# A change to a kernel

A Trainium2 kernel in raw Bass. Each change is traced through the code before it is run; then its result is given, and at the end why.

## The inputs

From the reference program:

~~~python
D_MODEL = 1024
BATCH = 1
SEQ = 512
DEPTH = 1
DA_HEADS = 4
DA_HEAD_DIM = 128
DA_V_DIM = 2 * DA_HEAD_DIM
DA_COLS = DA_HEADS * DA_V_DIM
MLA_HEADS = 8
MLA_NOPE_DIM = 128
MLA_ROPE_DIM = 64
MLA_QK_DIM = MLA_NOPE_DIM + MLA_ROPE_DIM
MLA_V_DIM = 128
MLA_Q_RANK = 384
MLA_KV_RANK = 256
MLA_COLS = MLA_HEADS * MLA_V_DIM
ROPE_THETA = 10000.0
REL_BUCKETS = 32
REL_MAX_DISTANCE = 128
PEER_HEADS = 8
PEER_N_KEYS = 128
PEER_N_EXPERTS = PEER_N_KEYS * PEER_N_KEYS
PEER_KEY_DIM = 256
PEER_HALF = PEER_KEY_DIM // 2
PEER_TOPK = 16
N_BRANCHES = 2
Q_BLOCK = 128
TOKEN_BLOCK = 128
EPS = 1e-6
DA_Q_COLS = DA_HEADS * 2 * DA_HEAD_DIM
DA_K_COLS = DA_HEADS * 2 * DA_HEAD_DIM
DA_V_COLS = DA_HEADS * DA_V_DIM
GATE_COLS = N_BRANCHES * D_MODEL
IN_SPLITS = (DA_Q_COLS, DA_K_COLS, DA_V_COLS, MLA_Q_RANK, MLA_KV_RANK, MLA_ROPE_DIM, GATE_COLS)
IN_COLS = DA_Q_COLS + DA_K_COLS + DA_V_COLS + MLA_Q_RANK + MLA_KV_RANK + MLA_ROPE_DIM + GATE_COLS
~~~

The reference program's inputs, by name, type and shape:

~~~text
x: float32 [1, 512, 1024]
w_in: float32 [1, 1024, 5824]
attn_norm: float32 [1, 1024]
da_q_norm: float32 [1, 128]
da_k_norm: float32 [1, 128]
da_lambda_q1: float32 [1, 128]
da_lambda_k1: float32 [1, 128]
da_lambda_q2: float32 [1, 128]
da_lambda_k2: float32 [1, 128]
da_out_norm: float32 [1, 256]
da_proj: float32 [1, 1024, 1024]
mla_q_latent_norm: float32 [1, 384]
mla_w_uq: float32 [1, 384, 1536]
mla_kv_latent_norm: float32 [1, 256]
mla_w_ukv: float32 [1, 256, 2048]
mla_q_norm: float32 [1, 192]
mla_k_norm: float32 [1, 192]
mla_proj: float32 [1, 1024, 1024]
w_out: float32 [1, 1024, 1024]
rel_bias: float32 [32, 4]
ffn_norm: float32 [1, 1024]
peer_w_query: float32 [1, 1024, 2048]
peer_sub_keys: float32 [1, 8, 2, 128, 128]
peer_u: float32 [1, 16384, 1024]
peer_v: float32 [1, 16384, 1024]
~~~

## The kernel

This version passes the check below. Parts that the changes do not touch are left out, as marked.

~~~python
from contextlib import ExitStack
import concourse.bass as bass
from concourse import mybir
F32 = mybir.dt.float32
F32R = mybir.dt.float32r
U32 = mybir.dt.uint32
ALU = mybir.AluOpType
ACT = mybir.ActivationFunctionType
AX_X = mybir.AxisListType.X
P = 128
D = 1024
DC = D // P
# ... lines 13 to 16 left out
DA_HEADS, DA_DIM, DA_V = 4, 128, 256
MLA_HEADS, NOPE, ROPE, MLA_V = 8, 128, 64, 128
Q_RANK, KV_RANK = 384, 256
LAM_INIT = 0.8 - 0.6
KEYS, TOPK, PEER_HEADS = 128, 16, 8
HK = PEER_HEADS * TOPK
QA, KA, VA, CQ, CKV, KR, GATES, IN_TILES = 0, 8, 16, 24, 27, 29, 30, 46
MEANS = {"d": (D, 0, P), "da": (DA_DIM, 0, P), "cq": (Q_RANK, 0, P), "ckv": (KV_RANK, 0, P), "ya": (DA_V, 0, P),
         "mla": (NOPE + ROPE, 0, P), "mla_even": (NOPE + ROPE, 0, ROPE), "mla_odd": (NOPE + ROPE, ROPE, P)}
G_ATTN, G_FFN, G_DAQ, G_DAK, G_DAOUT, G_QLAT, G_KVLAT, G_MQN, G_MQR, G_MKN, G_MKR, G_LAM, G_COLS = (
    0, 8, 16, 17, 18, 20, 23, 25, 26, 27, 28, 29, 33)
BIAS_LEN = 640
# ... lines 29 to 35 left out
class Scope:
    def __init__(self, nc, name):
        self.nc, self.name, self.stack, self.sems = nc, name, ExitStack(), []
# ... lines 39 to 47 left out
    def sem(self, name):
        self.sems.append(self.nc.alloc_semaphore(f"{self.name}_{name}"))
        return self.sems[-1]
class Chain:
    def __init__(self, eng, sem):
        self.eng, self.sem, self.n = eng, sem, 0
    def __call__(self, ins):
        self.n += 1
        ins.then_inc(self.sem, 1)
        self.eng.wait_ge(self.sem, self.n)
# ... lines 58 to 68 left out
def wait_all(eng, waits):
    for sem, value in waits:
        eng.wait_ge(sem, value)
# ... lines 72 to 74 left out
    def vector(self, dve, k):
        pass
    def scalar(self, act, k):
        pass
    def gpsimd(self, pool, k):
        pass
class Range:
    def __init__(self, slots, outs, chunks, c0, dest, d0, ready=None):
        self.slots, self.outs, self.chunks, self.c0, self.dest, self.d0, self.ready = (
            slots, outs, chunks, c0, dest, d0, ready)
class Stream:
    def __init__(self, s, nc, weights, base, act, ranges, slots):
        self.nc, self.weights, self.base, self.act, self.slots = nc, weights, base, act, slots
        self.raw = s.sb("raw", [P, slots, D])
        self.half = [[s.sb(f"half{b}{h}", [P, D], F32R) for h in range(2)] for b in range(2)]
        self.acc = [s.ps(f"acc{b}", [P, T]) for b in range(2)]
        self.raw_in = [s.sem(f"raw_in{b}") for b in range(slots)]
        self.hi_done, self.lo_done, self.mm_done, self.out_done, self.opened = (
            s.sem(x) for x in ("hi_done", "lo_done", "mm_done", "out_done", "opened"))
# ... lines 94 to 104 left out
    def width(self, n):
        r = self.range_of(n)
        return r.outs * r.chunks * P
    def sync(self, sp):
        def load(n, r, lap):
            width = self.width(n) if isinstance(n, int) else D
            sp.wait_ge(self.lo_done, n + 1)
            sp.wait_ge(self.opened, 1)
            sp.dma_start(self.raw[:, r, 0:width],
                         self.weights[bass.ds(n + self.base, 1)].rearrange("o p f -> p (o f)")[:, 0:width]
                         ).then_inc(self.raw_in[r], 16)
        for r in self.ranges:
            if r.outs * r.chunks == DC:
                each(sp, r.n0, r.n0 + r.slots, self.slots, load)
            else:
                for n in range(r.n0, r.n0 + r.slots):
                    load(n, n % self.slots, n // self.slots)
    def round_weights(self, a, n, r, lap, width):
# ... lines 123 to 132 stand in the diff
                i = (n - rng.n0) * rng.outs + j
                par = (rng.m0 + (r - rng.n0) * rng.outs + j) % 2
                a.wait_ge(self.mm_done, i + (rng.m0 + 1))
                self.nc.scalar.activation(rng.dest[:, bass.ds(i + rng.d0, 1), :].rearrange("p o t -> p (o t)"),
                                          self.acc[par][:], ACT.Copy).then_inc(self.out_done, 1)
            if not isinstance(n, int) or n + 2 < self.count:
# ... lines 139 to 159 stand in the diff
            for j in range(rng.outs):
                par = (rng.m0 + (r - rng.n0) * rng.outs + j) % 2
                pe.wait_ge(self.out_done, (n - rng.n0) * rng.outs + (rng.m0 + j + 1))
                for c in range(rng.chunks):
                    if first and j == 0 and rng.ready:
                        pe.wait_ge(*rng.ready(c))
                    at = (j * rng.chunks + c) * P
# ... lines 167 to 171 left out
        if start == rng.n0:
            body(start, start % self.slots, start // self.slots, first=True)
            start += 1
        self.run(pe, start, end, body)
    def run(self, eng, start, end, body):
        whole = end - 2 if end - start > 2 * self.slots else end
        if end - start > 2 * self.slots:
            each(eng, start, whole, self.slots, body)
# ... lines 180 to 185 stand in the diff
    def at(self, k):
        start, end = k if isinstance(k, tuple) else (k, k + 1)
# ... lines 188 to 211 stand in the diff
                part.tensor(pe, k)
        @block.vector
        def _(dve):
            for part, k in order:
# ... lines 216 to 223 stand in the diff
    keyed = [((i + 0.5) / len(x), n, i, step) for n, x in enumerate(lists) for i, step in enumerate(x)]
    return [step for _, _, _, step in sorted(keyed, key=lambda t: t[:3])]
class Roots(Part):
    def __init__(self, s, nc, name, squares, runs, consts, bank, ring=2, common=None, sq=None):
        self.nc, self.squares, self.runs, self.consts, self.ring, self.common = (
            nc, squares, runs, consts, ring, common)
        self.columns = sum(len(x[2]) for x in squares)
        self.groups = sum(r[1] for r in runs)
        self.sums = bank[:, 0:self.columns * TB].rearrange("p (c b) -> p c b", b=TB)
        self.sq = sq if sq is not None else s.sb(f"{name}_sq", [P, ring, T])
        self.inv = s.sb(f"{name}_inv", [P, self.groups, TB])
        self.squared, self.summed, self.meaned, self.rooted, self.inverted, self.inner = (
            s.sem(f"{name}_{x}") for x in ("squared", "summed", "meaned", "rooted", "inverted", "inner"))
        self.col0, n = [], 0
        for x in squares:
# ... lines 239 to 245 stand in the diff
        return self.inverted, 1
    def scalar(self, act, k):
        nc = self.nc
        if k == "root":
            act.wait_ge(self.meaned, 1)
# ... lines 251 to 264 stand in the diff
            for b in range(TB):
                last = self.nc.tensor.matmul(self.sums[:, self.col0[k] + j, b:b + 1],
                                             self.sq[:, k % self.ring, b * P:(b + 1) * P],
                                             self.consts["over"][:, column:column + 1], start=True, stop=True)
        last.then_inc(self.summed, 1)
    def vector(self, dve, k):
        nc = self.nc
        if k != "root":
            return
        dve.wait_ge(self.summed, len(self.squares))
# ... lines 275 to 282 left out
        if self.common:
            start, end, col = self.common
# ... lines 285 to 289 left out
        dve.sem_inc(self.meaned, 1)
        dve.wait_ge(self.rooted, 1)
        nc.vector.reciprocal(self.inv[:], self.inv[:]).then_inc(self.inverted, 1)
class Apply(Part):
    def __init__(self, s, nc, name, groups, roots, consts, banks, split=None, free=(), tmp=None):
        self.nc, self.groups, self.roots, self.consts, self.banks, self.split, self.free = (
            nc, groups, roots, consts, banks, split, free)
        self.tmp = (tmp if tmp is not None else s.sb(f"{name}_tmp", [P, 2, T])) if split else None
        self.spread, self.scaled = s.sem(f"{name}_spread"), s.sem(f"{name}_scaled")
        if split:
            self.hi, self.lo = s.sem(f"{name}_hi"), s.sem(f"{name}_lo")
        self.first, n = [0], 0
        for _, outs in groups:
            n += len(outs)
            self.first.append(n)
    def steps(self, start=0, end=None):
        return [(self, k) for k in range(start, len(self.groups) if end is None else end)]
# ... lines 307 to 310 left out
    def tensor(self, pe, k):
        if k == 0:
            wait_all(pe, [self.roots.done()])
# ... lines 314 to 321 left out
    def vector(self, dve, k):
        nc = self.nc
        bank = self.banks[k % len(self.banks)]
        dve.wait_ge(self.spread, k + 1)
        for m, (tile, gain, dest) in enumerate(self.groups[k][1], start=self.first[k]):
            p0 = first_partition(tile)
            if self.split:
                if m >= 2:
                    dve.wait_ge(self.lo, m - 1)
                dest = self.tmp[:, m % 2, :]
            nc.vector.scalar_tensor_tensor(dest, tile, gain, bank[p0:p0 + tile.shape[0], :], ALU.mult, ALU.mult
                                           ).then_inc(self.scaled, 1)
    def scalar(self, act, k):
        if not self.split:
            return
        if k == 0:
            wait_all(act, self.free)
        for m, (_, _, chunk) in enumerate(self.groups[k][1], start=self.first[k]):
            act.wait_ge(self.scaled, m + 1)
            self.nc.scalar.activation(self.split[0][:, chunk, :], self.tmp[:, m % 2, :], ACT.Copy
                                      ).then_inc(self.hi, 1)
    def gpsimd(self, pool, k):
        if not self.split:
            return
        for m, (_, _, chunk) in enumerate(self.groups[k][1], start=self.first[k]):
            pool.wait_ge(self.hi, m + 1)
            self.nc.gpsimd.tensor_tensor(self.split[1][:, chunk, :], self.tmp[:, m % 2, :],
                                         self.split[0][:, chunk, :].bitcast(F32), ALU.subtract).then_inc(self.lo, 1)
class Attention(Part):
    def __init__(self, s, nc, blocks, consts, maps, vtiles, ps_s, ps_t, ps_o, neglam=None, factors_ready=(),
# ... lines 352 to 361 left out
        self.scored, self.maxed, self.exped, self.weighted, self.turned, self.turned_out, self.valued, self.stored, \
            self.inner = (s.sem(x) for x in ("scored", "maxed", "exped", "weighted", "turned", "turned_out",
                                             "valued", "stored", "inner"))
        self.chain = None
    def steps(self):
        return [(self, k) for k in range(len(self.blocks) + 3)]
    def tensor(self, pe, st):
        nc, N = self.nc, len(self.blocks)
        if st < N:
            n = st
            qb, pairs, _, _, _, _, ready = self.blocks[n]
# ... lines 373 to 461 left out
            nc.scalar.activation(self.blocks[n][5], self.ps_o[:, 0:self.vtiles * P].rearrange(
                "p (v q) -> p v q", v=self.vtiles), ACT.Copy).then_inc(self.stored, 1)
class Turn(Part):
# ... lines 465 to 472 stand in the diff
        tile, ready = self.tiles[n]
        wait_all(pe, ready)
        if n >= 2:
# ... lines 476 to 480 left out
    def scalar(self, act, n):
        act.wait_ge(self.turned, n + 1)
        self.nc.scalar.activation(self.tiles[n][0], self.banks[n % 2][:], ACT.Copy).then_inc(self.stored, 1)
class Rotate(Part):
    def __init__(self, s, nc, tiles, consts, bank):
        self.nc, self.tiles, self.consts, self.bank = nc, tiles, consts, bank
        self.turned = s.sb("rot_turned", [P, T])
        self.swapped, self.used, self.inner, self.rotated = (
            s.sem(f"rot_{x}") for x in ("swapped", "used", "inner", "rotated"))
        self.chain = None
    def steps(self):
        return [(self, k) for k in range(len(self.tiles))]
# ... lines 493 to 501 left out
    def vector(self, dve, n):
        nc, tile = self.nc, self.tiles[n][0]
        if self.chain is None:
            self.chain = Chain(dve, self.inner)
        dve.wait_ge(self.swapped, n + 1)
        if n >= 1:
            dve.wait_ge(self.rotated, n)
        nc.vector.tensor_tensor(self.turned[:], self.bank[:], self.consts["sin"][:], ALU.mult).then_inc(self.used, 1)
        self.chain(nc.vector.tensor_tensor(tile, tile, self.consts["cos"][:], ALU.mult))
        dve.wait_ge(self.used, n + 1)
        nc.vector.tensor_tensor(tile, tile, self.turned[:], ALU.add).then_inc(self.rotated, 1)
class Split(Part):
    def __init__(self, s, nc, name, tiles, act, free=()):
        self.nc, self.tiles, self.act, self.free = nc, tiles, act, free
        self.hi, self.lo = s.sem(f"{name}_hi"), s.sem(f"{name}_lo")
    def steps(self):
        return [(self, k) for k in range(len(self.tiles))]
    def chunk(self, c):
        return self.lo, c + 1
    def scalar(self, act, c):
        tile, ready = self.tiles[c]
        if c == 0:
            wait_all(act, self.free)
        wait_all(act, ready)
        self.nc.scalar.activation(self.act[0][:, c, :], tile, ACT.Copy).then_inc(self.hi, 1)
    def gpsimd(self, pool, c):
        pool.wait_ge(self.hi, c + 1)
        self.nc.gpsimd.tensor_tensor(self.act[1][:, c, :], self.tiles[c][0], self.act[0][:, c, :].bitcast(F32),
                                     ALU.subtract).then_inc(self.lo, 1)
class HandOver(Part):
    def __init__(self, *waits):
        self.waits = waits
    def tensor(self, pe, k):
        wait_all(pe, self.waits)
class Sigmoids(Part):
    def __init__(self, s, nc, gates):
        self.nc, self.gates = nc, gates.rearrange("p (g c) t -> p g c t", g=2)
        self.gated = s.sem("gated")
    def done(self, c):
        return self.gated, c + 1
    def scalar(self, act, c):
        g = self.gates[:, :, c, :]
        self.nc.scalar.activation(g, g, ACT.Sigmoid).then_inc(self.gated, 1)
class Merge(Part):
    def __init__(self, s, nc, ya, yb, gates, gated, yb_landed):
        self.nc, self.ya, self.yb, self.gates, self.gated, self.landed = nc, ya, yb, gates, gated, yb_landed
        self.inner, self.merged = s.sem("mg_inner"), s.sem("mg_merged")
    def done(self, c):
        return self.merged, c + 1
    def vector(self, dve, c):
        nc, ya, yb = self.nc, self.ya[:, c, :], self.yb[:, c, :]
        wait_all(dve, [self.gated(c)])
        nc.vector.tensor_tensor(ya, ya, self.gates[:, c, :], ALU.mult).then_inc(self.inner, 1)
        wait_all(dve, [self.landed(c)])
        nc.vector.tensor_tensor(yb, yb, self.gates[:, DC + c, :], ALU.mult).then_inc(self.inner, 1)
        dve.wait_ge(self.inner, 2 * c + 2)
        nc.vector.tensor_tensor(ya, ya, yb, ALU.add).then_inc(self.merged, 1)
class Residual(Part):
    def __init__(self, s, nc, x_dram, x2, projected, landed, x2_dram):
        self.nc, self.x_dram, self.x2, self.projected, self.landed, self.x2_dram = (
            nc, x_dram, x2, projected, landed, x2_dram)
        self.x_in, self.added, self.stored = s.sem("x_in"), s.sem("added"), s.sem("stored")
    def done(self, c):
        return self.added, c + 1
    def vector(self, dve, c):
        if c in ("load", "stored"):
            return
        dve.wait_ge(self.x_in, 16 * DC)
        wait_all(dve, [self.landed(c)])
        self.nc.vector.tensor_tensor(self.x2[:, c, :], self.x2[:, c, :], self.projected[:, c, :], ALU.add
                                     ).then_inc(self.added, 1)
    def scalar(self, act, c):
        if c == "load":
            for k in range(DC):
                act.dma_start(self.x2[:, k, :], self.x_dram[k]).then_inc(self.x_in, 16)
        elif c == "stored":
            act.wait_ge(self.stored, 16 * DC)
        else:
            act.wait_ge(self.added, c + 1)
            act.dma_start(self.x2_dram[c], self.x2[:, c, :]).then_inc(self.stored, 16)
class Tables(Part):
    def __init__(self, s, nc, dram, consts, bias, neglam, gains_in, row, banks):
        self.nc, self.dram, self.consts, self.bias, self.neglam, self.gains_in, self.row, self.banks = (
            nc, dram, consts, bias, neglam, gains_in, row, banks)
# ... lines 586 to 590 left out
        (self.filled, self.rel_in, self.wide, self.rowed, self.row_out, self.skewed, self.inner, self.lam_mm,
         self.lam_exp, self.prodd, self.bias_mm) = (
            s.sem(f"tb_{x}") for x in ("filled", "rel_in", "wide", "rowed", "row_out", "skewed", "inner", "lam_mm",
                                       "lam_exp", "prodd", "bias_mm"))
    def done(self):
        return self.skewed, 16 * DA_HEADS
    def gpsimd(self, pool, k):
        nc = self.nc
        if k == 0:
            nc.gpsimd.memset(self.relb[32:33, :], NEG).then_inc(self.filled, 1)
            pool.dma_start(self.relb[0:32, :], self.dram["rel_bias"][:, :]).then_inc(self.rel_in, 16)
            pool.dma_start(self.onehot[:], self.dram["onehot"][:, :]).then_inc(self.rel_in, 16)
        elif k == 1:
            pool.wait_ge(self.rowed, DA_HEADS + 1)
            pool.dma_start(self.dram["skew"].rearrange("h (q n) -> q h n", n=BIAS_LEN), self.row[:]
                           ).then_inc(self.row_out, 16)
        elif k == 2:
            pool.wait_ge(self.row_out, 16)
            for h in range(DA_HEADS):
                src = self.dram["skew"][h, P - 1:P - 1 + P * (BIAS_LEN - 1)]
                pool.dma_start(self.bias[:, h, :], src.rearrange("(q n) -> q n", n=BIAS_LEN - 1)[:, 0:T]
                               ).then_inc(self.skewed, 16)
    def vector(self, dve, k):
        if k > 0:
            return
        nc, g = self.nc, self.consts["gains"]
        chain = Chain(dve, self.inner)
        dve.wait_ge(self.filled, 1)
        dve.wait_ge(self.rel_in, 32)
        for h in range(DA_HEADS):
            nc.vector.tensor_copy(self.relw[:, h, :], self.relb[:, h:h + 1].to_broadcast([33, P])
                                  ).then_inc(self.wide, 1)
        wait_all(dve, [self.gains_in])
# ... lines 624 to 630 left out
            chain(nc.vector.tensor_scalar(g[:, kg:kg + 1], g[:, kg:kg + 1], g[:, qg:qg + 1], scale, ALU.mult,
                                          ALU.mult))
        dve.wait_ge(self.lam_exp, 1)
        chain(nc.vector.tensor_tensor(self.neglam[:], self.lam[:, 1:2], self.lam[:, 0:1], ALU.subtract))
        chain(nc.vector.tensor_scalar(self.neglam[:], self.neglam[:], -LAM_INIT, None, ALU.add))
    def tensor(self, pe, k):
        if k > 0:
            return
        nc = self.nc
        pe.wait_ge(self.wide, DA_HEADS)
        for h in range(DA_HEADS):
            nc.tensor.matmul(self.banks[h][:], self.relw[:, h, :], self.onehot[:, 0:T], start=True, stop=True
                             ).then_inc(self.bias_mm, 1)
# ... lines 644 to 647 left out
        last.then_inc(self.bias_mm, 1)
        pe.wait_ge(self.prodd, 2)
        pe.wait_ge(self.rowed, 2)
        nc.tensor.matmul(self.banks[1][:, 0:2], self.consts["ones"][:], self.prod[:], start=True, stop=True
                         ).then_inc(self.lam_mm, 1)
    def scalar(self, act, k):
        if k > 0:
            return
        nc = self.nc
        for h in range(DA_HEADS):
            act.wait_ge(self.bias_mm, h + 1)
            nc.scalar.activation(self.row[:, h, 0:T], self.banks[h][:], ACT.Copy).then_inc(self.rowed, 1)
        act.wait_ge(self.bias_mm, DA_HEADS + 1)
        nc.scalar.activation(self.row[:, :, T:BIAS_LEN], self.banks[0][:].rearrange("p (h n) -> p h n", n=P),
                             ACT.Copy).then_inc(self.rowed, 1)
        act.wait_ge(self.lam_mm, 1)
        nc.scalar.activation(self.lam[:], self.banks[1][:, 0:2], ACT.Exp).then_inc(self.lam_exp, 1)
CHUNK = 32
JG = 4
def first_layer(nc, query, dram, consts, act, spilled, gates):
    H, K = PEER_HEADS, TOPK
# ... lines 669 to 675 left out
    with Scope(nc, "fl") as s:
# ... lines 677 to 679 left out
        keys = s.sb("keys", [P, 2 * H, KEYS])
# ... lines 681 to 699 left out
        u_in = [s.sem(f"u_in{r}") for r in range(4)]
        spill_out = [s.sem(f"spill_out{b}") for b in range(2)]
        grid_out = [s.sem(f"grid_out{b}") for b in range(2)]
        u_hi, u_lo, a_done, gelued, opened = (s.sem(x) for x in ("u_hi", "u_lo", "a_done", "gelued", "opened"))
        keys_in, scored, score_out, inner, shifted, exped, picked, turned, pick_out = (
            s.sem(x) for x in ("keys_in", "scored", "score_out", "inner", "shifted", "exped", "picked", "turned",
                               "pick_out"))
        rows_i, rows_j, quad_done, quad_out = (s.sem(x) for x in ("rows_i", "rows_j", "quad_done", "quad_out"))
# ... lines 708 to 731 left out
        with nc.Block() as block:
            @block.sync
            def _(sp):
                sp.dma_start(keys[:], dram["keys"].rearrange("p (g n) -> p g n", n=KEYS)).then_inc(keys_in, 16)
                def load(n, r):
                    sp.wait_ge(u_lo, n + 1)
                    sp.wait_ge(opened, 1)
                    sp.dma_start(u_raw[:, r, :], dram["u"][bass.ds(n, 1)].rearrange("o p f -> p (o f)")
                                 ).then_inc(u_in[r], 16)
                def store(n, r):
                    sp.wait_ge(gelued, n + 3)
                    sp.wait_ge(opened, 1)
# ... lines 744 to 750 left out
                def store_chunk(tb, chunk, slot):
                    sp.wait_ge(quad_out, chunk * (CHUNK // QUAD) + (CHUNK // QUAD + 2))
                    sp.wait_ge(opened, 1)
# ... lines 754 to 769 left out
                for b in range(2):
                    sp.wait_ge(spill_out[b], 16 * KEYS // 2 + 16)
                    sp.wait_ge(grid_out[b], 16 * (T // CHUNK // 2) + 16)
            @block.gpsimd
            def _(pool):
                for count, free in ((u_lo, 4), (a_done, 2), (gelued, 2), (quad_done, 2), (quad_out, 2)):
                    pool.sem_inc(count, free)
# ... lines 777 to 780 left out
                def rest(n, r, lap):
                    pool.wait_ge(u_hi, n + 1)
                    nc.gpsimd.tensor_tensor(u[r % 2][1][:], u_raw[:, r, :], u[r % 2][0][:].bitcast(F32), ALU.subtract
                                            ).then_inc(u_lo, 1)
                each(pool, 0, KEYS, 4, rest)
            @block.tensor
            def _(pe):
# ... lines 788 to 821 left out
            def _(a):
# ... lines 823 to 860 left out
            def _(dve):
# ... lines 862 to 865 left out
                def sync():
                    dve.wait_ge(inner, count[0])
# ... lines 868 to 935 left out
def second_layer(nc, dram, spilled, gates, x2_dram, out):
    U = 2 * JG
    with Scope(nc, "sl") as s:
# ... lines 939 to 947 left out
        gel_in = [s.sem(f"gel_in{r}") for r in range(4)]
        gate_in = [s.sem(f"gate_in{b}") for b in range(2)]
        v_hi, v_lo, w_done, w_hi, w_lo, b_done, opened, added, stored, x2_in = (
            s.sem(x) for x in ("v_hi", "v_lo", "w_done", "w_hi", "w_lo", "b_done", "opened", "added", "stored",
                               "x2_in"))
        with nc.Block() as block:
            @block.sync
            def _(sp):
                def load(buffer, source, n, free, count, landed):
                    sp.wait_ge(free, count)
                    sp.wait_ge(opened, 1)
                    sp.dma_start(buffer, source[bass.ds(n, 1)].rearrange("o p f -> p (o f)")).then_inc(landed, 16)
# ... lines 960 to 968 left out
                for c in range(DC):
                    sp.dma_start(total[:, c, :], x2_dram[c]).then_inc(x2_in, 16)
                for c in range(DC):
                    sp.wait_ge(added, c + 1)
                    sp.dma_start(out[c], total[:, c, :]).then_inc(stored, 16)
                sp.wait_ge(stored, 16 * DC)
            @block.scalar
            def _(a):
                a.sem_inc(b_done, 2)
                def one_j(n, k, lap):
                    a.wait_ge(v_in[k % 4], lap * 32 + (16 * (k // 4) + 16))
                    a.wait_ge(b_done, n + 1)
                    nc.scalar.activation(v[k % 2][0][:], v_raw[:, k % 4, :], ACT.Copy).then_inc(v_hi, 1)
                    a.wait_ge(w_done, n + (U + 1))
                    nc.scalar.activation(w[k % 2][0][:], weighted[:, k % 2, :], ACT.Copy).then_inc(w_hi, 1)
                each(a, 0, KEYS, U, one_j)
            @block.vector
            def _(dve):
                dve.sem_inc(w_done, U)
                dve.sem_inc(v_lo, 4)
                dve.sem_inc(opened, 1)
                dve.sem_inc(w_lo, 2)
# ... lines 991 to 1005 left out
                def body(n, k, lap):
# ... lines 1007 to 1014 left out
                for c in range(DC):
                    dve.wait_ge(b_done, KEYS + 2)
                    nc.vector.tensor_tensor(total[:, c, :], total[:, c, :], ps[c][:], ALU.add).then_inc(added, 1)
            @block.tensor
            def _(pe):
# ... lines 1020 to 1033 left out
def program(nc, dram, out):
    USED_SEMAPHORES.clear()
    dram["skew"] = nc.dram_tensor("skew", [DA_HEADS, P * BIAS_LEN], F32).ap()
    gates = nc.dram_tensor("gates", [KEYS // JG, P, T // CHUNK, JG * CHUNK], F32).ap()
    spilled = nc.dram_tensor("spilled", [KEYS, P, T], F32).ap()
    x2_dram = nc.dram_tensor("x2", [DC, P, T], F32).ap()
    with Scope(nc, "all") as s:
# ... lines 1041 to 1047 left out
        with Scope(nc, "mix") as m:
# ... lines 1049 to 1053 left out
            with Scope(nc, "ltn") as a:
                extra = a.sb("extra", [P, 12, T])
                latent(nc, dram, consts, act, gain, wide, more, tile, extra)
                merge_and_query(nc, dram, consts, act, gain, wide, more, extra, x2_dram)
        recycle_semaphores(nc)
        first_layer(nc, wide, dram, consts, act, spilled, gates)
        second_layer(nc, dram, spilled, gates, x2_dram, out)
def differential(nc, dram, consts, bias, neglam, act, gain, wide, more, tile):
    with Scope(nc, "df") as s:
        lead = Range(16, 1, DC, 0, wide, 0)
        rest = Range(KR + 1 - 16, 1, DC, 0, more, 0)
        gate = Range(IN_TILES - GATES, 1, DC, 0, more, GATES - 16)
        stream = Stream(s, nc, dram["w"], 0, act, [lead, rest, gate], 4)
        ps_s = [[s.ps(f"s{b}{m}", [P, T]) for m in range(2)] for b in range(2)]
        ps_t, ps_o = s.ps("t", [P, T]), s.ps("o", [P, T])
        gains_in, consts_in, filled, x_in = (s.sem(x) for x in ("gains_in", "consts_in", "filled", "x_in"))
        xT = more[:, CQ - 16:CQ - 16 + DC, :]
        row = more[:, GATES - 16 + 4:GATES - 16 + 9, :].rearrange("p a t -> p (a t)").rearrange(
            "p (h n) -> p h n", n=BIAS_LEN)
        sq, tmp = s.sb("sq", [P, 2, T]), s.sb("tmp", [P, 2, T])
        x_roots = Roots(s, nc, "nx", [(xT[:, c, :], [(x_in, 16 * (c + 1))], ["d"])
                                      for c in range(DC)], [(0, 1, DC)], consts, ps_s[0][0], sq=sq)
        x_norm = Apply(s, nc, "ax", [(0, [(xT[:, c, :], gain(G_ATTN + c), c) for c in range(DC)])], x_roots,
                       consts, [ps_s[0][1]], split=act, tmp=tmp)
        lead.ready = x_norm.chunk
        tables = Tables(s, nc, dram, consts, bias, neglam, (gains_in, 16), row, [ps_s[1][0], ps_s[1][1], ps_t, ps_o])
        roots = Roots(s, nc, "nqk", [(tile(n), [stream.landed(lead, n)], ["da"])
                                     for n in range(QA, VA)], [(0, 16, 1)], consts, ps_s[0][0], sq=sq)
        keys = Apply(s, nc, "ak", [(n, [(tile(n), gain(G_DAK), tile(n))]) for n in range(KA, VA)], roots, consts,
                     [ps_s[0][1], ps_s[1][0]])
        lat_roots = Roots(s, nc, "nl", [(tile(n), [stream.landed(rest, n - 16)], ["cq" if n < CKV else "ckv"]) for n in range(CQ, KR)],
                          [(0, 1, CKV - CQ), (CKV - CQ, 1, KR - CKV)], consts, ps_s[1][1], sq=sq)
        lat = Apply(s, nc, "al", [(0, [(tile(CQ + c), gain(G_QLAT + c), tile(CQ + c)) for c in range(CKV - CQ)]),
                                  (1, [(tile(CKV + c), gain(G_KVLAT + c), tile(CKV + c)) for c in range(KR - CKV)])],
                    lat_roots, consts, [ps_s[0][1], ps_s[1][0]])
        turn = Turn(s, nc, "tv", [(tile(VA + n), [stream.landed(rest, n)]) for n in range(CQ - VA)],
                    consts, [ps_t, ps_o])
        blocks = []
        for h in range(DA_HEADS):
            for qb in range(TB):
                blocks.append((qb, [[(tile(QA + 2 * h + k), tile(KA + 2 * h + k))] for k in range(2)],
                               [roots.inv[:, 2 * h + k, qb:qb + 1] for k in range(2)],
                               bias[:, h, :], [tile(VA + 2 * h + k) for k in range(2)],
                               wide[:, 2 * h:2 * h + 2, qb * P:(qb + 1) * P], [lat.done()]))
        attend = Attention(s, nc, blocks, consts, 2, 2, ps_s, ps_t, ps_o, neglam[:, 0:1],
                           factors_ready=[roots.done(), tables.done()], values_ready=[turn.done()])
        t_lead, t_rest, t_gate = Tiles(stream, lead), Tiles(stream, rest), Tiles(stream, gate)
        def sync(sp):
            for c in range(DC):
                sp.dma_start(xT[:, c, :], dram["xT"][c]).then_inc(x_in, 16)
            sp.dma_start(consts["gains"][:], dram["gains"][:, :]).then_inc(gains_in, 16)
            for name in ("ident", "iota"):
                sp.dma_start(consts[name][:], dram[name][:, :]).then_inc(consts_in, 16)
        class Fill(Part):
            def gpsimd(self, pool, k):
                if k == 0:
                    nc.gpsimd.memset(consts["ones"][:], 1.0).then_inc(filled, 1)
                    nc.gpsimd.memset(consts["eps"][:], EPS).then_inc(filled, 1)
                    nc.gpsimd.memset(consts["over"][:], 0.0).then_inc(filled, 1)
                    pool.wait_ge(filled, 3)
                    for n, (width, p0, p1) in enumerate(MEANS.values()):
                        nc.gpsimd.memset(consts["over"][p0:p1, n:n + 1], 1.0 / width).then_inc(filled, 1)
                        pool.wait_ge(filled, 4 + n)
            def tensor(self, pe, k):
                pe.wait_ge(filled, 3 + len(MEANS))
                if k == 1:
                    pe.wait_ge(consts_in, 32)
            def scalar(self, a, k):
                a.wait_ge(filled, 3 + len(MEANS))
            def vector(self, dve, k):
# ... lines 1124 to 1134 stand in the diff
                order.append((t_gate, k + 2))
        phase(nc, order, stream, sync)
def latent(nc, dram, consts, act, gain, wide, more, tile, extra):
    with Scope(nc, "la") as s:
        perm, cos, sin, mask = (s.sb(n, [P, w]) for n, w in (("perm", P), ("cos", T), ("sin", T), ("mask", T)))
        consts = dict(consts, perm=perm, cos=cos, sin=sin, mask=mask)
        consts_in = s.sem("consts_in")
# ... lines 1142 to 1144 left out
        r_qr = Range(2, 2, Q_RANK // P, 0, extra, 8)
# ... lines 1146 to 1149 left out
        stream = Stream(s, nc, dram["w"], IN_TILES, act, [r_qr, r_qn, r_v, r_kn, r_da], 2)
        lat = Split(s, nc, "sl", [(tile(CQ + c), []) for c in range(KR - CQ)], act)
        r_qr.ready = lat.chunk
# ... lines 1153 to 1155 left out
        half = lambda h: slice(ROPE * (h % 2), ROPE * (h % 2) + ROPE)
# ... lines 1157 to 1162 left out
        squares = [(tile(n), [], ["ya"]) for n in range(2 * DA_HEADS)]
# ... lines 1164 to 1171 left out
        roots = Roots(s, nc, "r", squares, [(0, DA_HEADS, 2), (c_q, MLA_HEADS, 2), (c_k, MLA_HEADS, 1)], consts,
                      ps_n, common=(K0, K0 + MLA_HEADS, c_k + MLA_HEADS))
        keys = Apply(s, nc, "ak", [(K0 + h, [(kn(h), gain(G_MKN), kn(h)), (kr(h), g_of(G_MKR, h), kr_out(h))])
                                   for h in range(MLA_HEADS)], roots, consts, [ps_b])
        turn = Turn(s, nc, "tw", [(more[:, h, :], [stream.landed(r_v, h)]) for h in range(MLA_HEADS)], consts,
# ... lines 1177 to 1186 left out
        attend = Attention(s, nc, blocks, consts, 1, 1, ps_s, ps_t, ps_o, factors_ready=[roots.done()],
                           values_ready=[turn.done()])
        def sync(sp):
            for name, t in (("perm", perm), ("cos", cos), ("sin", sin), ("mask", mask)):
                sp.dma_start(t[:], dram[name][:, :]).then_inc(consts_in, 16)
        class ConstsIn(Part):
            def tensor(self, pe, k):
                pe.wait_ge(consts_in, 64)
            def vector(self, dve, k):
# ... lines 1196 to 1202 stand in the diff
        order += weave(turn.steps(), roots.sum_steps(n_q)) + roots.root_step()
        da, steps = t(r_da), attend.steps()
        order += keys.steps(0, 2) + ya.steps(0, 1)
        for k, step in enumerate(steps):
            order.append(step)
            if k % 2 == 0:
                order += ya.steps(k // 2 + 1, k // 2 + 2) if k // 2 + 1 < DA_HEADS else []
            if k % TB == 1:
                order += keys.steps(k // TB + 2, k // TB + 3) if k // TB + 2 < MLA_HEADS else []
# ... lines 1212 to 1215 left out
def merge_and_query(nc, dram, consts, act, gain, wide, more, extra, x2_dram):
    with Scope(nc, "mq") as s:
        x2 = more[:, 0:DC, :]
        r_mla = Range(DC, 1, DC, 0, extra, 0)
        r_out = Range(DC, 1, DC, 0, extra, 0)
        r_q = Range(2 * PEER_HEADS, 1, DC, 0, wide, 0)
        stream = Stream(s, nc, dram["w"], IN_TILES + 18, act, [r_mla, r_out, r_q], 4)
        yb = Split(s, nc, "syb", [(extra[:, c, :], []) for c in range(DC)], act)
# ... lines 1224 to 1226 left out
        merge = Merge(s, nc, wide, extra, gates, sig.done, lambda c: stream.landed(r_mla, c))
        merged = Split(s, nc, "sm", [(wide[:, c, :], [merge.done(c)]) for c in range(DC)], act,
                       free=[stream.used(r_mla)])
        r_out.ready = merged.chunk
        add = Residual(s, nc, dram["xT"], x2, extra, lambda c: stream.landed(r_out, c), x2_dram)
        roots = Roots(s, nc, "nx2", [(x2[:, c, :], [add.done(c)], ["d"]) for c in range(DC)],
                      [(0, 1, DC)], consts, s.ps("n", [P, T]))
# ... lines 1234 to 1246 stand in the diff
    import numpy as np
    c = {"ident": np.eye(P, dtype=np.float32)}
    c["iota"] = np.tile(np.arange(KEYS, dtype=np.float32), (P, 1))
# ... lines 1250 to 1269 left out
def kernel(**inputs):
# ... lines 1271 to 1274 left out
    def tiles(w):
# ... lines 1276 to 1312 left out
    arrays, dram = {}, {}
    for name, x in data.items():
        arrays[f"in_{name}"] = x
        dram[name] = nc.dram_tensor(f"in_{name}", x.shape, F32, kind="ExternalInput").ap()
# ... lines 1317 to 1320 left out
~~~

## The check

Each version is built for the chip and then run in the instruction-level simulator with its race detector on. The run must end, and the outputs must be finite and agree with the reference within bounds. A version can fail by a data race, a semaphore race, a deadlock, NaN or inf, wrong values, a read of memory that it has not written, or a refusal by the build. The simulator fills memory that was never written with NaN and refuses most reads of bytes that still belong to an earlier tile. The race detector takes semaphore waits and drains, with what follows from them, as order. Queue order serves between TensorE's matmuls and transposes, except in the row-tile case below; on another engine it does not order a compute instruction's write after an earlier compute instruction's read, whatever the distance. It also counts as data races, when nothing orders them, two engines on one PSUM bank and 32-partition quadrant, reads included; two matmuls from different row tiles of one tiling mode into one bank and quadrant; and two Pool instructions in which different Q7 cores both read or both write the same 16 partitions, the cores being counted from each operand's start partition. A wait on an engine's compute instruction covers its earlier compute instructions. Most reads of SBUF or PSUM bytes last written under another tensor's name are refused, padding included.

## Change 1, to the kernel above

~~~diff
--- before.py
+++ after.py
@@ -123,10 +123,6 @@
         a.wait_ge(self.raw_in[r], lap * 16 + 16)
         self.nc.scalar.activation(self.half[r % 2][0][:, 0:width], self.raw[:, r, 0:width], ACT.Copy
                                   ).then_inc(self.hi_done, 1)
-    def open_scalar(self, a):
-        a.sem_inc(self.out_done, 2)
-        for n in range(2):
-            self.round_weights(a, n, n % self.slots, n // self.slots, self.width(n))
     def scalar(self, a, rng, start, end):
         def body(n, r, lap):
             for j in range(rng.outs):
@@ -139,21 +135,16 @@
                 self.round_weights(a, n + 2, (r + 2) % self.slots, lap + (r + 2) // self.slots,
                                    self.width(n + 2) if isinstance(n, int) else D)
         self.run(a, start, end, body)
-    def rest(self, pool, n, r, width):
-        pool.wait_ge(self.hi_done, n + 1)
-        self.nc.gpsimd.tensor_tensor(self.half[r % 2][1][:, 0:width], self.raw[:, r, 0:width],
+    def rest(self, dve, n, r, width):
+        dve.wait_ge(self.hi_done, n + 1)
+        self.nc.vector.tensor_tensor(self.half[r % 2][1][:, 0:width], self.raw[:, r, 0:width],
                                      self.half[r % 2][0][:, 0:width].bitcast(F32), ALU.subtract
                                      ).then_inc(self.lo_done, 1)
-    def open_gpsimd(self, pool):
-        pool.sem_inc(self.lo_done, self.slots)
-        pool.sem_inc(self.opened, 1)
-        for n in range(2):
-            self.rest(pool, n, n % self.slots, self.width(n))
-    def gpsimd(self, pool, rng, start, end):
+    def vector(self, dve, rng, start, end):
         def body(n, r, lap):
             if not isinstance(n, int) or n + 2 < self.count:
-                self.rest(pool, n + 2, (r + 2) % self.slots, self.width(n + 2) if isinstance(n, int) else D)
-        self.run(pool, start, end, body)
+                self.rest(dve, n + 2, (r + 2) % self.slots, self.width(n + 2) if isinstance(n, int) else D)
+        self.run(dve, start, end, body)
     def tensor(self, pe, rng, start, end):
         def body(n, r, lap, first=False):
             pe.wait_ge(self.lo_done, n + (self.slots + 1))
@@ -180,6 +171,15 @@
             start = whole
         for n in range(start, end):
             body(n, n % self.slots, n // self.slots)
+class Opening(Part):
+    def __init__(self, stream):
+        self.stream = stream
+    def steps(self):
+        return [(self, n) for n in range(2)]
+    def scalar(self, act, n):
+        self.stream.round_weights(act, n, n, 0, self.stream.width(n))
+    def vector(self, dve, n):
+        self.stream.rest(dve, n, n, self.stream.width(n))
 class Tiles(Part):
     def __init__(self, stream, rng):
         self.stream, self.rng = stream, rng
@@ -188,24 +188,24 @@
         return self.rng, self.rng.n0 + start, self.rng.n0 + end
     def tensor(self, pe, k):
         self.stream.tensor(pe, *self.at(k))
-    def gpsimd(self, pool, k):
-        self.stream.gpsimd(pool, *self.at(k))
+    def vector(self, dve, k):
+        self.stream.vector(dve, *self.at(k))
     def scalar(self, act, k):
         self.stream.scalar(act, *self.at(k))
-def phase(nc, order, stream=None, sync=None):
+def phase(nc, order, stream, sync=None):
     with nc.Block() as block:
         @block.sync
         def _(sp):
             if sync:
                 sync(sp)
-            if stream:
-                stream.sync(sp)
+            stream.sync(sp)
         @block.gpsimd
-        def _(p):
-            if stream:
-                stream.open_gpsimd(p)
+        def _(pool):
+            pool.sem_inc(stream.lo_done, stream.slots)
+            pool.sem_inc(stream.out_done, 2)
+            pool.sem_inc(stream.opened, 1)
             for part, k in order:
-                part.gpsimd(p, k)
+                part.gpsimd(pool, k)
         @block.tensor
         def _(pe):
             for part, k in order:
@@ -216,8 +216,6 @@
                 part.vector(dve, k)
         @block.scalar
         def _(act):
-            if stream:
-                stream.open_scalar(act)
             for part, k in order:
                 part.scalar(act, k)
 def weave(*lists):
@@ -239,7 +237,7 @@
             self.col0.append(n)
             n += len(x[2])
     def sum_steps(self, start=0, end=None):
-        return [(self, k) for k in range(start, len(self.squares) if end is None else end)]
+        return [(self, k) for k in range(start, len(self.squares) + 1 if end is None else end)]
     def root_step(self):
         return [(self, "root")]
     def done(self):
@@ -251,14 +249,17 @@
             nc.scalar.activation(self.inv[:], self.inv[:], ACT.Sqrt, bias=self.consts["eps"][:, 0:1]
                                  ).then_inc(self.rooted, 1)
             return
+        if k == len(self.squares):
+            return
         tile, waits, _ = self.squares[k]
         wait_all(act, waits)
         if k >= self.ring:
             act.wait_ge(self.summed, k - self.ring + 1)
         nc.scalar.activation(self.sq[:, k % self.ring, :], tile, ACT.Square).then_inc(self.squared, 1)
     def tensor(self, pe, k):
-        if k == "root":
+        if k in ("root", 0):
             return
+        k -= 1
         pe.wait_ge(self.squared, k + 1)
         for j, name in enumerate(self.squares[k][2]):
             column = list(MEANS).index(name)
@@ -465,8 +466,8 @@
     def __init__(self, s, nc, name, tiles, consts, banks):
         self.nc, self.tiles, self.consts, self.banks = nc, tiles, consts, banks
         self.turned, self.stored = s.sem(f"{name}_turned"), s.sem(f"{name}_stored")
-    def steps(self):
-        return [(self, k) for k in range(len(self.tiles))]
+    def steps(self, start=0, end=None):
+        return [(self, k) for k in range(start, len(self.tiles) if end is None else end)]
     def done(self):
         return self.stored, len(self.tiles)
     def tensor(self, pe, n):
@@ -1124,11 +1125,13 @@
                 if k == 1:
                     dve.wait_ge(gains_in, 16)
         fill = Fill()
-        order = [(fill, 0), (tables, 0)] + x_roots.sum_steps() + x_roots.root_step() + [(fill, 1)] + x_norm.steps()
-        order += [(tables, 1), (tables, 2), (t_lead, (0, 16))]
-        order += weave(roots.sum_steps() + roots.root_step() + keys.steps(), [(t_rest, k) for k in range(rest.slots)])
-        order += weave(lat_roots.sum_steps() + lat_roots.root_step() + lat.steps(), turn.steps(),
-                       [(t_gate, k) for k in range(2)])
+        order = [(fill, 0)] + x_roots.sum_steps() + Opening(stream).steps() + x_roots.root_step()
+        order += [(fill, 1)] + x_norm.steps() + [(t_lead, (0, 2)), (tables, 0), (t_lead, (2, 4)), (tables, 1)]
+        order += [(tables, 2), (t_lead, (4, 16))]
+        order += weave(roots.sum_steps(), [(t_rest, k) for k in range(8)]) + roots.root_step()
+        order += [(t_rest, 8)] + weave(keys.steps(), turn.steps(0, 6), [(t_rest, k) for k in range(9, rest.slots)])
+        order += weave(lat_roots.sum_steps(), turn.steps(6), [(t_gate, 0)]) + lat_roots.root_step()
+        order += [(t_gate, 1)] + lat.steps()
         for k, step in enumerate(attend.steps()):
             order.append(step)
             if k + 2 < gate.slots:
@@ -1196,7 +1199,7 @@
                 dve.wait_ge(consts_in, 64)
         t = lambda r: [(Tiles(stream, r), k) for k in range(r.slots)]
         n_ya, n_q = 2 * DA_HEADS, 2 * DA_HEADS + 3 * MLA_HEADS // 2
-        order = lat.steps() + t(r_qr) + [(ConstsIn(), 0)]
+        order = weave(lat.steps(), Opening(stream).steps()) + t(r_qr) + [(ConstsIn(), 0)]
         order += weave(t(r_qn), rot.steps(), roots.sum_steps(0, n_ya))
         order += weave(t(r_v) + t(r_kn), roots.sum_steps(n_ya, n_q))
         order += [(HandOver(rot.done(4)), 0)]
@@ -1234,13 +1237,13 @@
         norm = Apply(s, nc, "ax2", [(0, [(x2[:, c, :], gain(G_FFN + c), c) for c in range(DC)])], roots, consts,
                      [s.ps("b", [P, T])], split=act, free=[stream.used(r_out)])
         r_q.ready = norm.chunk
-        order = [(add, "load")] + yb.steps()
+        order = [(add, "load")] + weave(yb.steps()[:2], Opening(stream).steps()) + yb.steps()[2:]
         for c in range(DC):
             order += [(Tiles(stream, r_mla), c), (sig, c), (merge, c)]
         order += merged.steps()
         for c in range(DC):
-            order += [(Tiles(stream, r_out), c), (add, c)] + (roots.sum_steps(c - 1, c) if c else [])
-        order += roots.sum_steps(DC - 1) + roots.root_step() + norm.steps()
+            order += [(Tiles(stream, r_out), c), (add, c)] + roots.sum_steps(c, c + 1)
+        order += roots.sum_steps(DC) + roots.root_step() + norm.steps()
         order += [(Tiles(stream, r_q), (0, r_q.slots)), (add, "stored")]
         phase(nc, order, stream)
 def shape_constants():
~~~

### Trace

1. Hunks in order:
- `open_scalar` goes. It held ACT's `sem_inc(out_done, 2)` and the rounding of tiles 0 and 1.
- `rest` moves from Pool to DVE and still writes `half[.][1]` and increments `lo_done`. `open_gpsimd` goes, and `Stream.gpsimd` becomes `Stream.vector`.
- A new `Opening` part does tiles 0 and 1 on ACT and DVE.
- `Tiles` and `phase` follow. Pool issues `lo_done += slots`, `out_done += 2`, `opened += 1`.
- `Roots.sum_steps` defaults to `len+1` steps, and PE handles square k-1 at step k.
- `Turn.steps` takes a range.
- The orders in differential, latent and merge_and_query change; `(tables, 0)` moves behind lead tiles 0 and 1.

2. Does `lo_done`, now raised by two engines, admit a wait that either can meet? SP's load 0 waits `lo_done >= 1`, then `opened >= 1`. DVE's first increment needs `hi_done >= 1`, hence ACT past `raw_in[0] >= 16`, hence load 0, hence Pool's increments. So Pool's 4 (or 2 in latent) always come first. Load 4 waits for 5, which is 4 plus rest 0. PE tile 0 waits for `0 + 4 + 1 = 5`, likewise rest 0. Ordered by `sp.wait_ge(self.opened, 1)`.

3. `out_done` gets 2 from Pool and 1 per copy from ACT. PE waits for 1 at tile 0. ACT's first copy waits `mm_done >= 1`, after that PE wait. Tile 2 waits for 3: Pool's 2 and copy 0. Before any `out_done` wait PE has passed `lo_done >= slots+1`, which follows `opened`, and Pool issued `out_done` before `opened`. No other increment can substitute.

4. Buffer reuse by the DVE `rest`. For tile n+2, ACT's body first waits for `mm_done` of all outputs of tile n, then rounds into `half[r%2][0]` and raises `hi_done`. DVE waits `hi_done >= n+3`. PE's reads of both halves of tile n are therefore finished, and PE had waited for rest n, so DVE's earlier write and read are covered too. The raw slot is reloaded only at `lo_done >= n+slots+1`, behind rest n, which itself follows ACT's read. Both WAR cases are closed without queue order.

5. Operand rules: two SBUF fp32 inputs and an F32R output, all from partition 0. The start quadrants match, so the Trainium skill's VectorE hang condition (two SBUF inputs in different start quadrants) is not met. Size and shape are unchanged.

6. Deadlock through DVE's in-order stream? In step n, PE needs rest n (step n-2 or Opening), ACT needs PE of step n and load n+2, and DVE needs ACT of step n. With 2 slots, load n+2 waits `lo_done >= n+3`, meaning rest n, two steps back. First trip in latent: Opening gives rests 0 and 1; load 2 waits for 3, met by rest 0; tile 0's ACT then rounds tile 2. Last trip: `n + 2 < self.count` stops it on both ACT and DVE. All waits point to the same or an earlier step, with no cycle inside a step.

7. `t_lead` is cut into (0,2), (2,4), (4,16). The first two run unrolled; `first=True` occurs only at start 0. The third has 12 > 8, so `whole = 14`: `each` over 4..13, then 14 and 15. Is `each` sound at a start of 4? Its body is left out, but the passing code calls it from 1 on PE and from 16 on ACT for `r_q`, so a nonzero start carries r and lap. In the loop n+2 peaks at 15, width D. DVE ignores lap.

8. `Roots` delay. Explicit ranges: latent has (0,8), (8,20) and (20, len+1), each k once. PE at k=0 returns; k=1 does matmul 0; k=len does the last one, where ACT returns. `summed` reaches `len(squares)` before "root". ACT square k waits `summed >= k-1`, the matmul of k-2, done at step k-1 on PE: earlier, so there is no hang. In merge_and_query the loop gives k=0..7 and `sum_steps(DC)` gives [8]. Square c waits for `add.done(c)`, on DVE just before it.

9. The shared `sq` ring: the first two squares of a new Roots wait for no `summed`. `lat_roots` starts after `roots.root_step()`, whose ACT part waits for `meaned`, which DVE raises after `summed >= 16`. `roots` starts behind the ACT root of `x_roots`. Closed in both places.

10. PSUM banks after the reordering. Tables uses `ps_s[1][0]`, `ps_s[1][1]`, `ps_t`, `ps_o`, last read by ACT in `(tables, 0)`. `keys` writes `ps_s[1][0]` behind `roots.done()`, which follows later ACT work. `turn` writes `ps_t` behind `landed(rest, n)`, an ACT copy after tables. `lat_roots` writes `ps_s[1][1]` behind its `squared`. `lat` writes the keys banks behind `lat_roots.done()`, a DVE instruction after every keys product. `ps_s[0][0]` is rewritten after `x_roots` was inverted.

11. SBUF after the reordering. `row` is more[18..22], xT is more[8..15], rest writes more[0..13], gates 0 and 1 write more[14..15]. None of these reaches `row` before gate 4 in the attention loop, whose position is unchanged. xT is consumed by `x_norm`, and lead tile 0 waits for its chunks. `turn` steps 0..5 need rest 0..5, landed before `(t_rest, 8)`; steps 6 and 7 precede attention. `lat_roots` needs rest 8..12, all placed before it. Tables alters gain columns such as G_DAK after `x_norm` read columns 0..7: disjoint.

12. Waits lost with `open_scalar`: ACT formerly passed `raw_in[0]`, `raw_in[1]` and the tables waits before squaring xT. Now the squares rest on `(x_in, 16 * (c + 1))` alone, with eight DMAs sharing `x_in`. The skill warns that two DMAs in flight on one semaphore can fill each other's counts. Do the removed waits matter to order? They named later DMAs, and by the same skill page DMA completion is not FIFO, so they ordered no xT load either. The x_in waits and their DMAs are textually unchanged. A detector that accepted them before has the same edges; some residual doubt stays.

13. Tables on the new schedule: Pool issues `relb` and `onehot` after its `x_norm` subtractions. DVE waits `filled` and `rel_in`, PE waits `wide`, ACT `bias_mm`, all inside one step. Its scratch allocations are left out; the printed constructor arguments name no buffer of lead or `x_norm`. The left-out end of latent's order cannot be judged either.

14. Weighing: no certain fault was found. The riskiest new access is DVE's write of `half[r%2][1]`, closed by `dve.wait_ge(self.hi_done, n + 1)` behind ACT's `mm_done` wait. The next is the exposed per-chunk `x_in` wait. The forecast is that the version passes.

Verdict before the run: it passes the check (chance of passing: 83 in 100).

### Result

The version failed with a semaphore race.

~~~text
SemaphoreRace: Activation (I-2364) waits for semaphore $112 df_x_in >= 16, which can be met by SP (I-52) (incremented it to 16) and also by SP (I-58) (incremented it to 112): on hardware the wait may pass after either.
~~~

## Trying a fix

Step 12 names this wait but wrongly dismisses it. ACT (I-2364) waits for `df_x_in >= 16`; SP's I-52 brought the count to 16 and I-58 to 112 = 7 * 16. All eight xT loads raise `x_in`, and nothing orders the seventh after the wait or the first load's increments, so partial arrivals of several loads can make up 16. Before the change, ACT reached the squares only after `raw_in[0]`, `raw_in[1]` and `(tables, 0)`, which likely placed the x loads' increments before the wait. Removing `open_scalar` and moving `(tables, 0)` exposed it. The chunk waits for 32 to 112 have the same slip. Each must count every load: 16 * DC = 128, as `Residual` already does. That needs no further semaphore. Other printed multi-load waits such as `consts_in` and `rel_in` use totals.

~~~diff
--- before.py
+++ after.py
@@ -1073,5 +1073,5 @@
             "p (h n) -> p h n", n=BIAS_LEN)
         sq, tmp = s.sb("sq", [P, 2, T]), s.sb("tmp", [P, 2, T])
-        x_roots = Roots(s, nc, "nx", [(xT[:, c, :], [(x_in, 16 * (c + 1))], ["d"])
+        x_roots = Roots(s, nc, "nx", [(xT[:, c, :], [(x_in, 16 * DC)], ["d"])
                                       for c in range(DC)], [(0, 1, DC)], consts, ps_s[0][0], sq=sq)
         x_norm = Apply(s, nc, "ax", [(0, [(xT[:, c, :], gain(G_ATTN + c), c) for c in range(DC)])], x_roots,
~~~

A count of 128 needs all sixteen increments of all eight loads, so no other set can meet any of the eight waits, and every chunk has landed before its square. SP issues those loads without waiting on ACT, so no deadlock arises; no semaphore or space is added. The remaining risk is a second fault that this early stop hid, in the moved `(tables, 0)`, in left-out lines or in DVE's new stream. The traced edges there look sound, so a pass is likely. Chance of passing: 80 in 100.

The patched version failed with a data race.

~~~text
RaceCondition: Serialization hazard (Pool instruction with Q7 core 2 writing SBUF partitions 32-47 then Pool instruction with Q7 core 0 writing SBUF partitions 32-47): the earlier instruction is Pool instruction #24 and engine Pool is only synchronized with Pool instructions through #22 when the current instruction issues; two Q7 cores both reading, or both writing, the same 16 SBUF partitions at the same time can corrupt data and hang the Pool engine (seen on trn2 hardware). Make the Pool engine wait for the earlier instruction's completion before it issues the current one.
Earlier instruction:
I-248 :  PL TensorTensor wait:S[df_ax_hi]>=8 out=[dt.float32r@all_act1_set+3584:[[4096, 128], [1, 512]]] in=[dt.float32@df_tmp_set+512:[[1024, 128], [1, 512]], dt.float32@all_act0_set+3584:[[4096, 128], [1, 512]]] op=AluOpType.subtract  update:S[df_ax_lo]++1
Current instruction:
[cut]
~~~

### A second try, on top of the first

The run got past the `x_in` race; another fault that it hid now shows. I-248 is the subtraction for chunk 7 in `x_norm`: it writes act[1] on all partitions and raises `df_ax_lo`. The Pool instruction after it, cut in the message, is very likely `memset(self.relb[32:33, :], NEG)`: counted from start partition 32, core 0 handles 32-47, which core 2 handled in I-248. The change moved `(tables, 0)` from before the squares to after `x_norm` without a wait; formerly the memset followed `pool.wait_ge(filled, 4 + n)`. Pool is synchronized only through #22; I-248 is #24. A Pool wait for all DC = 8 `lo` increments is needed; one before `(tables, 0)` keeps the new order. The other printed Pool subtractions start at partition 0, so cores agree.

~~~diff
--- before.py
+++ after.py
@@ -1116,4 +1116,6 @@
                         nc.gpsimd.memset(consts["over"][p0:p1, n:n + 1], 1.0 / width).then_inc(filled, 1)
                         pool.wait_ge(filled, 4 + n)
+                elif k == 2:
+                    pool.wait_ge(x_norm.lo, DC)
             def tensor(self, pe, k):
                 pe.wait_ge(filled, 3 + len(MEANS))
@@ -1127,5 +1129,5 @@
         fill = Fill()
         order = [(fill, 0)] + x_roots.sum_steps() + Opening(stream).steps() + x_roots.root_step()
-        order += [(fill, 1)] + x_norm.steps() + [(t_lead, (0, 2)), (tables, 0), (t_lead, (2, 4)), (tables, 1)]
+        order += [(fill, 1)] + x_norm.steps() + [(t_lead, (0, 2)), (fill, 2), (tables, 0), (t_lead, (2, 4)), (tables, 1)]
         order += [(tables, 2), (t_lead, (4, 16))]
         order += weave(roots.sum_steps(), [(t_rest, k) for k in range(8)]) + roots.root_step()
~~~

`x_norm` has eight chunks, so `lo` ends at exactly 8, and only Pool's earlier subtractions raise it; the wait can neither hang nor be met early. It covers I-248 before the memset issues. On the other engines `(fill, 2)` repeats waits on `filled` that were already met. No semaphore or space is added. The detector stopped early, so later phases and left-out lines remain the risk, but their printed waits look closed. Chance of passing: 82 in 100.

The patched version passed the check.

The pass confirms both waits together; the patched version was not run on a chip. Each cures its race, though `16 * DC` adds more order than needed: early squares also wait for loads that they do not read. Try 1's "Each must count every load" is false, since one semaphore per load would serve; its reliance on `(tables, 0)` touches left-out lines. Try 2's `(fill, 2)` repeats no wait on DVE, whose branch is `if k == 1`. Its message had the current instruction cut: that this is the memset is inferred from the printed order, and the pass with a wait just before it agrees.

## Why change 1 failed

An increment that a wait did not count is safe when it is ordered after the wait, or after the increments that the wait counted. The printed `sync` loop gives neither among the eight loads. In the passing kernel `open_scalar` came first on ACT, and its `raw_in` loads are issued after xT, so their full counts probably settled `x_in`. No run isolates which wait protected it.

The second fault has its own rule, from the check: queue order on Pool does not keep two instructions apart when different Q7 cores both read or both write the same 16 partitions, the cores being counted from each start partition. In the passing kernel the wait on `filled` kept the memset apart from the Pool instructions before it. The `x_norm` subtractions came after the memset, and their waits on `hi` followed it through ACT's part of `(tables, 0)`.

A chip is exposed to both. Increments of several loads in flight can fill a prefix before the first load has landed, so ACT could square stale bytes; the Q7 hazard is real on trn2. By the Trainium skill's DMA page, an increment lands only after every earlier write from its engine. The `raw_in` loads span 128 partitions and so use all 16 engines; their full count also covered the xT loads before them.

The trace in hindsight. Step 12 went wrong. It cited the right rule, that DMAs in flight on one semaphore fill each other's counts, then dismissed it: "A detector that accepted them before has the same edges". The step itself had just listed edges that were gone, ahead of ACT's first square.

"They ordered no xT load either" is false as well. The page's example of completion out of order is a later DMA on fewer engines than the earlier one, while the `raw_in` loads use all 16.

Step 13 noted that Pool reaches the `relb` work after its `x_norm` subtractions, but looked only at the DMAs and the waits of the other engines. It passed over the memset of `self.relb[32:33, :]` and its start partition. Step 5 had checked operand rules for DVE alone.

Step 14 ranked "the exposed per-chunk `x_in` wait" second, below a write that its own chain of waits had closed, and named no second fault.

To carry over. When a change moves or removes waits that ran before a prefix wait on a semaphore shared by several in-flight DMAs, count which increments can meet that wait in the new order. Unchanged wait and DMA lines do not show that it is still safe. When a Pool instruction moves, compare the partitions that each Q7 core reads and writes, counted from the start partition, with those of every neighbouring Pool instruction that no wait separates from it.
